# A change to a kernel

A Trainium2 kernel in raw Bass. Each change is traced through the code before it is run; then its result is given, and at the end why.

## The inputs

From the reference program:

~~~python
D_MODEL = 2048
BATCH = 1
SEQ = 256
DEPTH = 1
DEC_BATCH = 8
DEC_SEQ = 4
PAST_LEN = 2048
PAGE_SIZE = 128
D_MIX = D_MODEL
D_MLSTM = D_MIX // 2
N_HEADS = 4
HEAD_DIM = D_MLSTM // N_HEADS
D_CONV = D_MIX - D_MLSTM
CONV_WIDTH = 31
D_FF = 5632
CHUNK = 64
EPS = 1e-6
FFN_RES = 0.5
D_IN = 4 * D_MLSTM + 2 * D_CONV + 2 * N_HEADS
kernel_name = "hymba_mlstm_conformerconv_macaron_step"
_drawn_inputs = setup_inputs
def setup_inputs(seed: int = 0) -> dict:
    key = jax.random.key(seed)
    ks = iter(jax.random.split(key, 40))
    nrm = lambda shape, s: jax.random.normal(next(ks), shape, jnp.float32) * s
    gain = lambda shape: 1.0 + nrm(shape, 0.05)
    Lr = DEPTH
    b_f = jnp.broadcast_to(jnp.linspace(3.0, 6.0, N_HEADS, dtype=jnp.float32), (Lr, N_HEADS)) + nrm((Lr, N_HEADS), 0.01)
    return {
        "x_prompt": nrm((BATCH, SEQ, D_MODEL), 1.0),
        "x_sample": nrm((DEC_BATCH, DEC_SEQ, D_MODEL), 1.0),
        "state_mlstm_C": nrm((Lr, DEC_BATCH, N_HEADS, HEAD_DIM, HEAD_DIM), 0.1),
        "state_mlstm_n": nrm((Lr, DEC_BATCH, N_HEADS, HEAD_DIM), 0.1),
        "state_mlstm_m": nrm((Lr, DEC_BATCH, N_HEADS), 1.0),
        "state_conv": nrm((Lr, DEC_BATCH, CONV_WIDTH - 1, D_CONV), 0.5),
        "g_ffn1_pre": gain((Lr, D_MODEL)),
        "w_ffn1_gate": nrm((Lr, D_MODEL, D_FF), D_MODEL ** -0.5),
        "w_ffn1_up": nrm((Lr, D_MODEL, D_FF), D_MODEL ** -0.5),
        "w_ffn1_down": nrm((Lr, D_FF, D_MODEL), D_FF ** -0.5),
        "g_ffn1_post": gain((Lr, D_MODEL)),
        "g_mix_pre": gain((Lr, D_MODEL)),
        "w_in": nrm((Lr, D_MODEL, D_IN), D_MODEL ** -0.5),
        "b_igate": nrm((Lr, N_HEADS), 0.1),
        "b_fgate": b_f,
        "w_dw": nrm((Lr, CONV_WIDTH, D_CONV), CONV_WIDTH ** -0.5),
        "b_dw": nrm((Lr, D_CONV), 0.02),
        "g_conv_ln": gain((Lr, D_CONV)),
        "b_conv_ln": nrm((Lr, D_CONV), 0.02),
        "w_out": nrm((Lr, D_MIX, D_MODEL), D_MIX ** -0.5),
        "g_mix_post": gain((Lr, D_MODEL)),
        "g_ffn2_pre": gain((Lr, D_MODEL)),
        "w_ffn2_gate": nrm((Lr, D_MODEL, D_FF), D_MODEL ** -0.5),
        "w_ffn2_up": nrm((Lr, D_MODEL, D_FF), D_MODEL ** -0.5),
        "w_ffn2_down": nrm((Lr, D_FF, D_MODEL), D_FF ** -0.5),
        "g_ffn2_post": gain((Lr, D_MODEL)),
    }
def setup_inputs(seed=0):
    import zlib
    import numpy as np
    out = dict(_drawn_inputs(seed))
    spreads = {}
    factors = {'b_dw': 3.473, 'b_conv_ln': 7.614, 'g_ffn2_post': 3.455}
    for name, (base, spread) in spreads.items():
        noise = np.random.default_rng([zlib.crc32(name.encode()), seed]).standard_normal(out[name].shape)
        drawn = base * np.exp(spread * noise) if base else spread * noise
        out[name] = __import__('jax').numpy.asarray(drawn.astype(out[name].dtype))
    for name, factor in factors.items():
        out[name] = (out[name] * factor).astype(out[name].dtype)
    return out
~~~

## The kernel

This version passes the check below. Parts that the changes do not touch are left out, as marked.

~~~python
from contextlib import ExitStack
import concourse.bass as bass
import concourse.mybir as mybir
import numpy as np
F32 = mybir.dt.float32
F32R = mybir.dt.float32r
ALU = mybir.AluOpType
ACT = mybir.ActivationFunctionType
AX_X = mybir.AxisListType.X
P = 128
D_MODEL = 2048
D_FF = 5632
SEQ = 256
NB, NT = 8, 4
NS = NB * NT
TOK = SEQ + NS
H, DH = 4, 256
DC = DH // P
D_MLSTM = H * DH
D_CONV = D_MODEL - D_MLSTM
TAPS = 31
HIST = TAPS - 1
EPS = 1e-6
XC = D_MODEL // P
# ... lines 25 to 52 left out
GAINS = ("g_ffn1_pre", "g_ffn1_post", "g_mix_pre", "g_mix_post", "g_ffn2_pre", "g_ffn2_post")
V_TAP = len(GAINS) * XC
V_BDW = V_TAP + CC * TAPS
V_GLN = V_BDW + CC
V_BLN = V_GLN + CC
VEC = V_BLN + CC
R_BM, R_EM, R_WI, R_GK, ROWS = 0, TOK, 2 * TOK, 2 * TOK + NS, 3 * TOK + NS
PADT = 1 + SEQ + NB * (1 + NT)
UP_W = HIST + SEQ + NB * (HIST + NT)
DEC_AT = HIST + SEQ
DEC_W = HIST + NT
# ... lines 64 to 77 left out
Q_GROUP = 4
PAR = NB // Q_GROUP
COPIES = P // NS
UNIT = PAR * NT
# ... lines 82 to 120 left out
        self.eng, self.sem, self.base, self.k, self.i, self.per = eng, sem, 0, 0, None, 0
# ... lines 122 to 130 left out
def hybrid_layer_kernel(nc, stream, x_in, vecs, gate_w, gate_vec, c_in, n_in, conv_in,
                        y_out, cp_out, np_out, cs_out, ns_out, m_out, conv_out):
    with ExitStack() as ctx:
        def sb(name, shape, dt=F32):
            return ctx.enter_context(nc.sbuf_tensor(name, shape, dt))
        def sem(name):
            return ctx.enter_context(nc.semaphore(name))
# ... lines 138 to 142 left out
        vec = sb("vec", [P, VEC])
# ... lines 144 to 205 left out
        vm = place("vm", [P, PAR, DH], F32R, vm_at)
# ... lines 207 to 212 left out
        late_c = place("late_c", [P, H, DC, DH], F32, vm_at)
        upad_at = arena[0]
        upad = place("upad", [P, 2, UP_W])
        prod_at = arena[0]
        prod = place("prod", [P, NT, NB, TAPS])
        lnb = place("lnb", [P, 7, TOK], F32, upad_at)
        assert upad_at + 4 * 7 * TOK <= arena[0]
        mask4 = place("mask4", [P, P // UNIT, PAR], F32, prod_at)
        rows = place("rows", [H, R_GK], F32, prod_at)
        both = place("both", [NS + H, SEQ + P], F32, prod_at + 4 * R_GK)
        assert prod_at + 4 * (R_GK + SEQ + P) <= arena[0]
        n0 = place("n0", [P, H, DC, NB])
        nns = place("nns", [P, H, DC, NB])
        nnp = place("nnp", [P, H, DC])
        nred = place("nred", [P, DC, NB])
        ntmp = place("ntmp", [P, DC, NB])
        mask = place("mask", [P, PAR])
        side = place("side", [P, 2, 2])
        colv = place("colv", [P, 2, H])
        qwn = place("qwn", [P, DC, NS])
        cap = place("cap", [P, NS])
        turn = place("turn", [P, 2])
        sel = place("sel", [P, NS + H])
        gv = place("gv", [H, 2 + NB])
        mout = place("mout", [H, 1 + NB])
        assert arena[0] <= nc.sbuf_usable_end, (arena, nc.sbuf_usable_end)
        rowc, rowg = both[0:H, :], both[NS:NS + H, :]
        def squares(h):
            flat = prod[:, :, :, :].rearrange("p t b k -> p (t b k)") if h < H - 1 else bc[:, 0, :]
            return flat[:, 0:(VBLOCKS + DBLOCKS) * NS].rearrange("p (q a) -> p q a", a=NS)
        key_squares = qkvo[:, 2, :, :].rearrange("p c t -> p (c t)")[:, 0:DC * SEQ].rearrange("p (q a) -> p q a", a=NS)
        def over(blocks, n):
            per = SEQ // NS
            return blocks[:, per * n:per * (n + 1), :].rearrange("p q a -> p (q a)")
        def in_order(t, n):
            return t[:, :, n, :, :].rearrange("p i c a -> p c i a")
        def natural(t):
            return t.rearrange("p (c i a) -> p c i a", c=DC, a=NS)
        def by_token(blocks):
            return blocks.rearrange("(n j) b h i a -> (j b) n h i a", j=P // NS)
        ysum = rpost
        own = bass.AP(ident, 0, [[P, P], [OWN_STEP, Q_GROUP], [1, UNIT]])
        qct = sq[:, :, :].rearrange("p a t -> p (a t)")[:, 0:DH]
# ... lines 256 to 261 stand in the diff
        gain_landed, first_landed, first_hi, first_lo = (sem("gain_landed"), sem("first_landed"), sem("first_hi"),
                                                         sem("first_lo"))
        vec_landed, small_landed = sem("vec_landed"), sem("small_landed")
        gates_landed, gates_scaled = sem("gates_landed"), sem("gates_scaled")
        sel_zero, sel_ready = sem("sel_zero"), sem("sel_ready")
        gates_part, gates_kept, gates_done, gates_read = (sem("gates_part"), sem("gates_kept"), sem("gates_done"),
                                                          sem("gates_read"))
        hi_ready = sem("hi_ready")
        lo_ready = [sem(f"lo_ready{s}") for s in range(SLOTS)]
        piece_done = sem("piece_done")
        tile_evicted = sem("tile_evicted")
        consts_ready = sem("consts_ready")
        x_hi, x_ready, x_new = sem("x_hi"), sem("x_ready"), sem("x_new")
        sq_ready, ssq_added, ssq_clear, sq_rest = sem("sq_ready"), sem("ssq_added"), sem("ssq_clear"), sem("sq_rest")
        xsq_ready, xsq_sum, t_ready = sem("xsq_ready"), sem("xsq_sum"), sem("t_ready")
        norm_sum, norm_sd = sem("norm_sum"), sem("norm_sd")
        norm_fac, norm_row, rstd_ready, rpost_ready = (sem("norm_fac"), sem("norm_row"), sem("rstd_ready"),
                                                       sem("rpost_ready"))
        y_scaled, y_new, y_pool, pool_t = sem("y_scaled"), sem("y_new"), sem("y_pool"), sem("pool_t")
        sig_ready, gated, h_f32, h_hi, h_ready = (sem("sig_ready"), sem("gated"), sem("h_f32"),
                                                  sem("h_hi"), sem("h_ready"))
        dve_chain, pool_chain = sem("dve_chain"), sem("pool_chain")
        pads_ready, gf_ready, az_ready, e_ready, ln_ready = (sem("pads_ready"), sem("gf_ready"), sem("az_ready"),
                                                             sem("e_ready"), sem("ln_ready"))
        args_ready, rows_ready, m_ready = sem("args_ready"), sem("rows_ready"), sem("m_ready")
        rows_stored, bc_landed = sem("rows_stored"), [sem(f"bc_landed{n}") for n in range(2)]
        both_zero, colT_done, col_ready = sem("both_zero"), sem("colT_done"), sem("col_ready")
        hist_landed, sigb_ready, u_ready = sem("hist_landed"), sem("sigb_ready"), sem("u_ready")
        tap_chain, red_ready, prod_ready = sem("tap_chain"), sem("red_ready"), sem("prod_ready")
        conv_done, ysum_added = sem("conv_done"), sem("ysum_added")
        w_exp, w_ready, wz_ready, mask_ready = sem("w_exp"), sem("w_ready"), sem("wz_ready"), sem("mask_ready")
        dec_hi, dec_lo, vm_ready = sem("dec_hi"), sem("dec_lo"), sem("vm_ready")
        keys4_ready, dec_stored, dec_landed = sem("keys4_ready"), sem("dec_stored"), sem("dec_landed")
        qw_ready, den_ready = sem("qw_ready"), sem("den_ready")
        qc_done, qc_evicted, cu_done, cu_evicted = (sem("qc_done"), sem("qc_evicted"), sem("cu_done"),
                                                    sem("cu_evicted"))
        sc_done, st_ready, num_done, rden_ready, ro_ready = (sem("sc_done"), sem("st_ready"), sem("num_done"),
                                                             sem("rden_ready"), sem("ro_ready"))
        osig_ready, hm_ready, hm_hi, mix_ready, kg_ready = (
            sem("osig_ready"), sem("hm_ready"), sem("hm_hi"), sem("mix_ready"), sem("kg_ready"))
        c_landed, out_stored, small_stored = sem("c_landed"), sem("out_stored"), sem("small_stored")
        m_stored, conv_stored, cs_stored, cp_stored = (sem("m_stored"), sem("conv_stored"), sem("cs_stored"),
                                                       sem("cp_stored"))
        ln_sum, ln_cent, ln_sq, ln_pair, ln_sqsum = (sem("ln_sum"), sem("ln_cent"), sem("ln_sq"), sem("ln_pair"),
                                                     sem("ln_sqsum"))
        ln_var, ln_sd, ln_t, ln_sig, ln_silu, ln_hi, conv_ready = (
            sem("ln_var"), sem("ln_sd"), sem("ln_t"), sem("ln_sig"), sem("ln_silu"), sem("ln_hi"), sem("conv_ready"))
        out0_done = sem("out0_done")
# ... lines 310 to 315 stand in the diff
        turn_ready, sums_ready = sem("turn_ready"), sem("sums_ready")
        v_turned, v_stored, v_landed = sem("v_turned"), sem("v_stored"), sem("v_landed")
        k_turned, k_stored, late_landed = sem("k_turned"), sem("k_stored"), sem("late_landed")
        late_done, late_copied = sem("late_done"), sem("late_copied")
        block = ctx.enter_context(nc.Block())
        def gain(name, c):
            k = GAINS.index(name) * XC + c
            return vec[:, k:k + 1]
        def padded(row, k):
            if k == 0:
                return row[:, 1:1 + SEQ]
            return row[:, 1 + SEQ:PADT].rearrange("h (b t) -> h b t", b=NB)[:, :, 1:1 + NT]
        def resets(row):
            return row[:, 1 + SEQ:PADT].rearrange("h (b t) -> h b t", b=NB)[:, :, 0:1]
        def compact(row, k):
            if k == 0:
                return row[:, 0:SEQ]
            return row[:, SEQ:TOK].rearrange("h (b t) -> h b t", b=NB)
        def copied(ap):
            return ap.rearrange("p (g u) -> p g u", g=Q_GROUP).unsqueeze(2).broadcast_to([ap.shape[0], Q_GROUP, COPIES, UNIT])
        def in_copies(ap):
            return ap.rearrange("p (g j u) -> p g j u", g=Q_GROUP, j=COPIES)
        def gated_head(h, e):
            return qkvo[:, 3, e, :] if h < H - 1 else bank[5 + e][:, 0:TOK]
        g_f, g_az, g_e, g_arg, g_wi = (gt[:, k, :] for k in range(5))
        def conv_a(h, j):
            return scr[:, j if h == 0 else 0, :]
        def conv_b(h, j):
            return scr[:, 5 + j if h == 0 else 1, :]
        def conv_sig(h, j):
            return scr[:, 2 + j if h == 0 else 2, :]
        def up_prompt(j, n, off=0):
            return upad[:, j, off:off + n]
        def up_dec(j, n, off=0):
            return upad[:, j, DEC_AT:UP_W].rearrange("p (b w) -> p b w", b=NB)[:, :, off:off + n]
        @block.sync
        def _(sp):
            def x_group(n):
                a, b = X_GROUPS[n]
                sp.dma_start(x[:, a:b, :], x_in[:, a:b, :]).then_inc(x_landed[n], 16)
            sp.dma_start(vec[:, 0:XC], vecs[:, 0:XC]).then_inc(gain_landed, 16)
            sp.dma_start(raw[:, 0, 0:FIRST * P], stream[0][:, 0:FIRST * P]).then_inc(first_landed, 16)
            x_group(1)
            sp.dma_start(raw[:, 0, FIRST * P:PIECE], stream[0][:, FIRST * P:PIECE]).then_inc(landed[0], 16)
# ... lines 360 to 370 left out
            sp.dma_start(vec[:, XC:VEC], vecs[:, XC:VEC]).then_inc(vec_landed, 16)
# ... lines 372 to 377 left out
            def decode_rows(h):
# ... lines 379 to 381 left out
                for q in range(Q_GROUP):
                    rows_of = turned_d[h][UNIT * q:UNIT * (q + 1), :, :].rearrange("u i x -> u (i x)")
                    sp.dma_start(dec[NS * q:NS * (q + 1), :, :, :, :].rearrange("p i n c a -> p (i n c a)"),
                                 rows_of.unsqueeze(0).broadcast_to([COPIES, UNIT, 2 * DH])).then_inc(dec_landed, 16)
# ... lines 386 to 428 left out
        def _(pe):
# ... lines 430 to 513 left out
            def post_norm(stage, banks):
# ... lines 515 to 523 left out
                for b in banks:
                    for c, lo in enumerate(BLOCKS):
                        mm = pe.transpose(bank[b][:, lo:lo + P], nfac[:, c:c + 1].broadcast_to([P, P]), ident[:, :])
# ... lines 527 to 596 left out
            def scores(h):
                pe.wait_ge(tile_evicted, tile_of(h, "q1") + 1)
                pe.wait_ge(keys4_ready, h + 1)
                if h:
                    pe.wait_ge(cu_evicted, NB * h)
# ... lines 602 to 612 left out
            def query_memory(h):
                pe.wait_ge(c_landed, 16 * (h + 1))
                pe.wait_ge(qw_ready, h + 1)
                pe.wait_ge(tap_chain, 2 * TAPS * (h + 1))
                if h == H - 1:
                    pe.wait_ge(ln_t, CC)
                for r in range(NB // Q_GROUP):
                    for c in range(DC):
                        for j in range(Q_GROUP):
                            mm = pe.matmul(bank[4][NS * j:NS * (j + 1), 0:DH], qw[:, c, r, :],
                                           C[:, PAR * j + r, c, :], start=(r + c == 0),
# ... lines 624 to 633 left out
            def attend(h):
# ... lines 635 to 637 left out
                if h:
                    pe.wait_ge(cu_evicted, NB * h)
# ... lines 640 to 648 left out
            def update_memory(h, n):
                if n:
                    pe.wait_ge(cu_evicted, NB * h + Q_GROUP)
                else:
                    pe.wait_ge(den_ready, h + 1)
                    pe.wait_ge(qc_evicted, h + 1)
                    pe.wait_ge(vm_ready, PAR * (h + 1))
                    if h < H - 1:
                        pe.wait_ge(heads_kept, DC * (h + 1))
                    else:
                        pe.wait_ge(mix_ready, DC * H)
# ... lines 660 to 666 left out
            def prompt_memory(h):
# ... lines 668 to 673 left out
                for c in range(DC):
                    for t in range(2):
                        of_head = slice(h * P, (h + 1) * P)
                        mm = pe.matmul(out[:, c * DH:(c + 1) * DH], late_kv[:, 1, c, t, of_head],
                                       late_kv[:, 0, :, t, of_head], start=(t == 0), stop=(t == 1))
# ... lines 679 to 732 left out
            for n in range(4 * early):
# ... lines 734 to 737 left out
                if j == 0:
                    piece_start(OUT_P + p, 0, None)
                    pe.wait_ge(mix_ready, early)
# ... lines 741 to 756 left out
            pe.wait_ge(mix_ready, 2 * H)
# ... lines 758 to 784 left out
        def _(act):
            def split_hi(g, per=0, i=None):
# ... lines 787 to 791 left out
                act.activation(whi[:, g % SLOTS, :], raw[:, g % SLOTS, :], ACT.Copy).then_inc(hi_ready, 1)
# ... lines 793 to 802 left out
            def early_operands(pre, post):
                act.activation(scr[:, 0, :], x[:, 0, :], ACT.Copy, scale=gain(pre, 0)).then_inc(old_first, 1)
                act.activation(y[:, 1, :], y[:, 1, :], ACT.Copy, scale=gain(post, 1)).then_inc(y_second, 1)
            def x_operands(g, pre, stage, splits):
                n_new, n_x = (XC - 2) * stage, XC * (stage + 1)
                act.wait_ge(norm_row, 2 * stage + 2)
                act.activation(rpost[:, :], bank[5][:, 0:TOK], ACT.Copy).then_inc(rpost_ready, 1)
                for c in range(1, XC):
# ... lines 811 to 813 left out
                    if c == 1:
                        act.wait_ge(x_ready, n_x + 1)
                        act.activation(x[:, 0, :], bank[6][:, 0:TOK], ACT.Copy).then_inc(x_first, 1)
# ... lines 817 to 820 left out
                    act.activation(xh[:, c, :], x[:, c, :], ACT.Copy, scale=gain(pre, c)).then_inc(x_hi, 1)
# ... lines 822 to 825 left out
            def first_operands():
# ... lines 827 to 829 left out
                def high(c):
                    group = [a <= c < b for a, b in X_GROUPS].index(True)
                    act.wait_ge(x_landed[group], 16)
                    act.activation(xh[:, c, :], x[:, c, :], ACT.Copy, scale=gain("g_ffn1_pre", c)).then_inc(x_hi, 1)
# ... lines 834 to 836 left out
                act.activation(whi[:, 0, 0:FIRST * P], raw[:, 0, 0:FIRST * P], ACT.Copy).then_inc(first_hi, 1)
# ... lines 838 to 841 left out
                act.activation(whi[:, 0, FIRST * P:PIECE], raw[:, 0, FIRST * P:PIECE], ACT.Copy).then_inc(hi_ready, 1)
                act.wait_ge(half_landed, 16)
                act.activation(whi[:, 1, 0:HALF], raw[:, 1, 0:HALF], ACT.Copy).then_inc(half_hi, 1)
                act.wait_ge(landed[1], 16)
                act.activation(whi[:, 1, HALF:PIECE], raw[:, 1, HALF:PIECE], ACT.Copy).then_inc(hi_ready, 1)
# ... lines 847 to 855 left out
            def ffn(g, T, f_from, sq_from, norm_at):
                for half, n in enumerate(FF_HALVES):
                    def gate_up(i, T, f, k, before, after):
# ... lines 859 to 867 left out
                        act.activation(hh[:, k, :], scr[:, 4, :], ACT.Copy).then_inc(h_hi, 1)
# ... lines 869 to 902 left out
            def down_body(g, T, tiles, n, per, i, half, sq_from, d0, norm_at):
                t = 0
                for p in range(per):
                    split_hi(g + p + LOOK, per, i)
                    if (p + 1) * CH >= (t + 1) * n:
                        if half == 1:
# ... lines 909 to 924 left out
                            if norm_at == 5:
                                act.activation(y[:, c, :], src, ACT.Copy, scale=gain("g_ffn2_post", c))\
                                   .then_inc(y_scaled, 1)
                            elif c == XC - 1:
                                act.activation(y[:, c, :], src, ACT.Copy).then_inc(tile_evicted, 1)
# ... lines 930 to 981 left out
            def spread_rows(h):
                act.dma_start(bc[:, h % 2, :], row_copy[h:h + 1, :].broadcast_to([P, ROWS])).then_inc(bc_landed[h % 2], 16)
            def head_part(h, k):
# ... lines 985 to 987 left out
                if h >= 2 and k == 0:
                    act.wait_ge(cu_evicted, NB * (h - 1))
# ... lines 990 to 998 left out
                        act.wait_ge(wz_ready, 1)
                    else:
                        act.wait_ge(st_ready, h)
                    act.wait_ge(bc_landed[h % 2], 16 * (h // 2 + 1))
                    act.activation(wt[:, 0:SEQ], bc[:, h % 2, R_BM:R_BM + SEQ], ACT.Exp, bias=col[:, 0, h:h + 1])
                    act.activation(wt[:, SEQ:SEQ + P], bc[:, h % 2, R_BM + P:R_BM + SEQ], ACT.Exp, bias=col[:, 2, h:h + 1])
                    act.wait_ge(cap_added, h + 1)
                    act.activation(wt[:, SEQ + P:SEQ + P + NS], wt[:, SEQ + P:SEQ + P + NS], ACT.Exp,
                                   bias=col[:, 4, h:h + 1]).then_inc(w_exp, 1)
                if k == 8:
                    act.wait_ge(tile_evicted, tile_of(h, "v1") + 1)
                    if h:
                        act.wait_ge(sc_done, h)
                    for c in range(DC):
                        last = act.activation(in_copies(keys4[:, c, :]), copied(qkvo[:, 1, c, SEQ:TOK]), ACT.Copy)
                    last.then_inc(keys4_ready, 1)
                if k == 9 + ROWS_LATER[h]:
                    act.wait_ge(v_turned, h + 1)
                    store_decode(h)
                if k == 10 + ROWS_LATER[h]:
                    store_squares(turned_v, h, squares(h), v_stored)
                if k == 13 + ROWS_LATER[h]:
                    act.wait_ge(dec_landed, 64 * (h + 1))
                    act.wait_ge(colv_ready, 1)
                    act.wait_ge(turn_ready, 2)
                    if h:
                        act.wait_ge(cu_done, NB * h)
                        act.wait_ge(qc_evicted, h)
                    act.activation(natural(vs[:, :]), in_order(dec, 0), ACT.Copy, scale=turn[:, 1:2])
                    act.activation(natural(both4[:, 0, :]), in_order(dec, 0), ACT.Copy, scale=colv[:, 1, h:h + 1])                       .then_inc(dec_hi, 1)
                    act.activation(natural(both4[:, 1, :]), in_order(dec, 1), ACT.Copy, scale=side[:, 1, 0:1])
                    act.wait_ge(dec_hi, 2 * h + 1)
                    act.activation(in_order(dec, 0), in_order(dec, 0), ACT.Copy, scale=colv[:, 0, h:h + 1])
                    act.activation(in_order(dec, 1), in_order(dec, 1), ACT.Copy, scale=side[:, 0, 0:1]).then_inc(dec_hi, 1)
                if k == 19:
                    act.wait_ge(k_turned, h + 1)
                    store_squares(turned_k, h, key_squares, k_stored)
                if k == 15 + ROWS_LATER[h]:
                    act.wait_ge(dec_lo, h + 1)
                    act.wait_ge(mask_ready, 1)
                    for r in range(PAR):
                        act.activation(vm[:, r, :], both4[:, 0, :].bitcast(F32), ACT.Copy, scale=mask[:, r:r + 1])\
                           .then_inc(vm_ready, 1)
                if k == 16 + LATE[h] and h < H - 1:
# ... lines 1043 to 1048 stand in the diff
            def gate_part(h, o):
                if o in (2, 4):
                    e = o // 2 - 1
                    act.wait_ge(tile_evicted, tile_of(h, f"o{e}") + 1)
                    if h:
                        act.wait_ge(mix_ready, 2 * h)
                    elif e == 0:
                        act.wait_ge(u_ready, 3)
                    act.activation(qkvo[:, 3, e, :], scr[:, 3, :], ACT.Sigmoid).then_inc(osig_ready, 1)
                if o in ((7, 7) if h == H - 1 else (5, 7)):
                    for e in (0, 1) if h == H - 1 else ((o - 5) // 2,):
                        act.wait_ge(hm_ready, 2 * h + e + 1)
                        act.activation(mh[:, h * DC + e, :], gated_head(h, e), ACT.Copy).then_inc(hm_hi, 1)
            def ln_part(p):
                if p == MIX - 6:
                    act.wait_ge(conv_stored, 16 * H)
                    act.wait_ge(u_ready, 2 * H)
                    act.wait_ge(ln_cent, 1)
                    act.activation(lnb[:, 0:4, :], yc[:, 0:4, :], ACT.Square).then_inc(ln_sq, 1)
                    act.wait_ge(ln_cent, 2)
                    act.activation(lnb[:, 4:7, :], yc[:, 4:7, :], ACT.Square).then_inc(ln_sq, 1)
                    act.activation(scr[:, 0, :], yc[:, 7, :], ACT.Square).then_inc(ln_sq, 1)
                if p == MIX - 3:
                    act.wait_ge(ln_var, 1)
                    act.activation(scr[:, 2, :], scr[:, 1, :], ACT.Sqrt).then_inc(ln_sd, 1)
                if p in (MIX - 2, MIX - 1):
                    for c in range(4 * (p - MIX + 2), 4 * (p - MIX + 3)):
                        act.wait_ge(ln_t, c + 1)
                        out = lnb[:, c, :] if c < 7 else scr[:, 0, :]
                        act.activation(out, yc[:, c, :], ACT.Sigmoid, bias=vec[:, V_BLN + c:V_BLN + c + 1])\
                           .then_inc(ln_sig, 1)
                if p in (MIX + 1, MIX + 2):
                    n = p - MIX - 1
                    act.wait_ge(piece_done, OUT_P)
                    act.wait_ge(ln_silu, 4 * (n + 1))
                    act.activation(xh[:, 4 * n:4 * n + 4, :], yc[:, 4 * n:4 * n + 4, :], ACT.Copy).then_inc(ln_hi, 1)
            for p in range(MIX_FROM, MIX + 8):
                split_hi(HEAD_P + p + LOOK)
                if p == MIX_FROM:
                    load_table(2, ACT.Sqrt)
                    act.wait_ge(gates_part, 1)
                    act.activation(scr[:, 4, :], bank[7][:, 0:TOK], ACT.Copy).then_inc(gates_kept, 1)
                    pre_root(2)
                    load_table(7, ACT.Exp)
                if p == 9:
                    gate_logs()
                if p == 12:
# ... lines 1096 to 1098 left out
                    act.dma_start(m_out[:, 0:NT], mout[:, 0:NT]).then_inc(m_stored, 16)
                    act.dma_start(m_out[:, NT:1 + NB], mout[:, NT:1 + NB]).then_inc(m_stored, 16)
# ... lines 1101 to 1105 left out
            def out_squares(t, first, i):
                act.wait_ge(tile_evicted, at(OUT_T + t + 1, 4, i))
                act.wait_ge(ssq_added, at(SQ_BUFS + XC - 1 + t - 1, 4, i))
                if first:
                    act.wait_ge(mix_ready, 2 * H)
# ... lines 1111 to 1129 left out
            act.activation(y[:, XC - 1, :], last, ACT.Copy).then_inc(tile_evicted, 1)
# ... lines 1131 to 1137 left out
            def store_memory(h):
                act.wait_ge(late_done, h + 1)
                act.activation(late_c[:, h, :, :].rearrange("p c e -> p (c e)"), bank[LATE_BANK[h]][:, :], ACT.Copy)\
# ... lines 1141 to 1144 left out
            act.activation(rpost[:, :], bank[5][:, 0:TOK], ACT.Copy).then_inc(rpost_ready, 1)
# ... lines 1146 to 1148 left out
        def _(dve):
# ... lines 1150 to 1196 left out
            def residual(g, stage, T, post, pre):
# ... lines 1198 to 1200 left out
                dve.scalar_tensor_tensor(out=t, in0=y[:, 0, :], scalar=gain(post, 0), in1=bank[4][:, 0:TOK],
                                         op0=ALU.mult, op1=ALU.mult).then_inc(t_ready, 1)
                dve.wait_ge(t_ready, n_t + 1)
# ... lines 1204 to 1207 left out
                dve.tensor_tensor(t, t, x[:, 0, :], ALU.add).then_inc(t_ready, 1)
                dve.wait_ge(t_ready, n_t + 2)
                dve.scalar_tensor_tensor(out=xl[:, 0, :], in0=t, scalar=gain(pre, 0), in1=xh[:, 0, :].bitcast(F32),
                                         op0=ALU.mult, op1=ALU.subtract).then_inc(x_ready, 1)
                for m, c in enumerate(range(2, XC)):
# ... lines 1213 to 1222 left out
                    dve.scalar_tensor_tensor(out=t, in0=y[:, c, :], scalar=gain(post, c), in1=bank[4][:, 0:TOK],
                                             op0=ALU.mult, op1=ALU.mult).then_inc(t_ready, 1)
                    dve.wait_ge(t_ready, n_t + m + 3)
# ... lines 1226 to 1231 left out
            def last_residual():
                dve.wait_ge(norm_row, 5)
                dve.wait_ge(y_scaled, LAST_GROUPS[-1][1])
                for n, (a, b) in enumerate(LAST_GROUPS):
# ... lines 1236 to 1238 left out
                    row = bank[4][:, 0:TOK].unsqueeze(1).broadcast_to([P, b - a, TOK])
# ... lines 1240 to 1351 left out
            dve.wait_ge(small_landed, 32)
# ... lines 1353 to 1387 left out
            link(dve.tensor_tensor_scan(mrun[:, :], lfm[:, :], igp[:, :], 0.0, ALU.add, ALU.max))
            for k in range(2):
                dve.tensor_tensor(compact(rows[:, R_BM:R_BM + TOK], k), padded(b_run, k), padded(mrun, k), ALU.subtract)
            dve.wait_ge(both_zero, 1)
            dve.tensor_tensor(rowc[:, 0:SEQ], padded(igp, 0), padded(b_run, 0), ALU.subtract)
            link(dve.tensor_tensor(g_e[:, 0:NS].rearrange("h (b t) -> h b t", b=NB), padded(igp, 1), padded(b_run, 1),
                                   ALU.subtract))
            dve.tensor_copy(in_copies(rowc[:, SEQ:SEQ + P]), copied(g_e[:, 0:NS]))
            link(dve.tensor_tensor(bm_dec, padded(b_run, 1), padded(mrun, 1), ALU.subtract))
            dve.tensor_tensor(g_arg[:, 0:NS].rearrange("h (b t) -> h b t", b=NB), g_e[:, 0:NS].rearrange("h (b t) -> h b t", b=NB),
                              bm_dec[:, :, NT - 1:NT].broadcast_to([H, NB, NT]), ALU.add)
            dve.tensor_tensor(g_wi[:, 0:NS].rearrange("h (b t) -> h b t", b=NB), bm_dec,
                              m0.broadcast_to([H, NB, NT]), ALU.add).then_inc(args_ready, 1)
            dve.tensor_copy(mout[:, 0:1], mrun[:, SEQ:SEQ + 1])
            dve.tensor_copy(mout[:, 1:1 + NB].rearrange("h (b t) -> h b t", t=1),
                            padded(mrun, 1)[:, :, NT - 1:NT]).then_inc(m_ready, 1)
            dve.wait_ge(cap_ready, 1)
            dve.tensor_reduce(ntmp[:, 0, 0:Q_GROUP], own, AX_X, ALU.add)
            link(dve.tensor_reduce(turn[:, 1:2], cap[:, :], AX_X, ALU.max))
            dve.tensor_reduce(turn[:, 0:1], ntmp[:, 0, 0:Q_GROUP], AX_X, ALU.add).then_inc(turn_ready, 1)
            dve.tensor_scalar(turn[:, 1:2], turn[:, 1:2], 0.0, None, ALU.is_ge).then_inc(turn_ready, 1)
            dve.wait_ge(low_ready, 2)
            dve.tensor_reduce(side[:, 0, 0:1], low16[:, :], AX_X, ALU.add)
            link(dve.tensor_reduce(side[:, 0, 1:2], low8[:, :], AX_X, ALU.add))
            dve.tensor_scalar(side[:, 1, :], side[:, 0, :], -2.0, 1.0, ALU.mult, ALU.add).then_inc(side_ready, 1)
            def tap(h, j, k):
                n = 2 * TAPS * h + 2 * k + j
                w = vec[:, V_TAP + (2 * h + j) * TAPS + k:V_TAP + (2 * h + j) * TAPS + k + 1]
                acc = bank[4][:, j * SEQ:(j + 1) * SEQ]
                out = acc if k < TAPS - 1 else yc[:, 2 * h + j, 0:SEQ]
                if k == 0:
                    b = vec[:, V_BDW + 2 * h + j:V_BDW + 2 * h + j + 1]
                    ins = dve.tensor_scalar(out, up_prompt(j, SEQ), w, b, ALU.mult, ALU.add)
                else:
                    dve.wait_ge(tap_chain, n - 1)
                    ins = dve.scalar_tensor_tensor(out=out, in0=up_prompt(j, SEQ, k), scalar=w, in1=acc,
                                                   op0=ALU.mult, op1=ALU.add)
                ins.then_inc(tap_chain, 1)
            def conv_decode(h):
                dve.wait_ge(v_stored, 64 * min(h + 1, H - 1))
                dve.wait_ge(dec_stored, 64 * min(h + 1, H - 1))
                for j in range(2):
                    n = 2 * h + j
                    if n:
# ... lines 1432 to 1437 stand in the diff
                    dve.tensor_reduce(y_dec, prod[:, :, :, :], AX_X, ALU.add).then_inc(red_ready, 1)
                for j in range(2):
                    n = 2 * h + j
                    dve.wait_ge(red_ready, n + 1)
                    dve.wait_ge(tap_chain, 2 * TAPS * (h + 1))
                    dve.tensor_scalar(yc[:, n, SEQ:TOK], yc[:, n, SEQ:TOK], vec[:, V_BDW + n:V_BDW + n + 1], None, ALU.add)\
                       .then_inc(conv_done, 1)
            def conv_part(h, c):
                if c == TAPS_FROM[h]:
                    dve.wait_ge(u_ready, 2 * h + 2)
                    dve.wait_ge(args_ready, 1)
                    if h:
                        dve.wait_ge(cu_evicted, NB * h)
                first = TAP_PAIRS[h] * (c - TAPS_FROM[h])
                if 0 <= first < TAPS:
                    for k in range(first, min(first + TAP_PAIRS[h], TAPS)):
                        for j in range(2):
                            tap(h, j, k)
                if h == H - 1 and c == TAPS_FROM[h] + -(-TAPS // TAP_PAIRS[h]):
                    conv_decode(h)
            def head_part(h, k):
                late = LATE[h] > 0
                if k == 7 and h == 0:
                    dve.wait_ge(colT_done, 1)
                    dve.tensor_copy(col[:, :, :].rearrange("p k h -> p (k h)"), bank[7][:, 0:6 * H])\
                       .then_inc(col_ready, 1)
                    dve.wait_ge(col_ready, 1)
                    dve.wait_ge(side_ready, 1)
                    for n in range(2):
                        last = dve.tensor_scalar(colv[:, n, :], col[:, 5, :], side[:, n, 1:2], None, ALU.mult)
                    last.then_inc(colv_ready, 1)
                if k == 8:
                    if h == 0:
                        dve.wait_ge(rows_stored, 48)
                    else:
                        dve.wait_ge(v_stored, 64 * h)
                        dve.wait_ge(dec_stored, 64 * h)
                    dve.wait_ge(tile_evicted, tile_of(h, "v1") + 1)
                    for c in range(DC):
                        dve.transpose(out=over(squares(h), c), in_=qkvo[:, 2, c, 0:SEQ])
                    for n in range(2):
                        for c in range(DC):
                            last = dve.transpose(out=squares(h)[:, VBLOCKS + DC * n + c, :], in_=qkvo[:, 2 - n, c, SEQ:TOK])
                    last.then_inc(v_turned, 1)
                if k == 18:
                    dve.wait_ge(kg_ready, h + 1)
                    dve.wait_ge(v_turned, h + 1)
                    for c in range(DC):
                        last = dve.transpose(out=over(key_squares, c), in_=scr[:, 5 + c, 0:SEQ])
                    last.then_inc(k_turned, 1)
                if k == 12:
                    dve.wait_ge(tile_evicted, tile_of(h, "q1") + 1)
                    dve.wait_ge(bc_landed[h % 2], 16 * (h // 2 + 1))
                    if h:
                        dve.wait_ge(num_done, 3 * h)
                    def of_turn(t, r):
                        return t.rearrange("p c (g r t) -> p c r g t", r=PAR, t=NT)[:, :, r, :, :]
                    for r in range(PAR):
                        w = bc[:, h % 2, R_WI:R_GK].unsqueeze(1).broadcast_to([P, DC, NS])
# ... lines 1497 to 1504 stand in the diff
                    dve.tensor_tensor(qwn[:, 0, :], qwn[:, 0, :], qwn[:, 1, :], ALU.add).then_inc(qw_ready, 1)
                if k == 13:
                    dve.wait_ge(sc_done, h + 1)
                    dve.wait_ge(w_ready, h + 1)
                    if h:
                        dve.wait_ge(num_done, 3 * h)
                        dve.wait_ge(ro_ready, 2 * h)
                    n = SEQ + P
                    dve.tensor_tensor(st[:, 0:n], bank[7][:, 0:n], wt[:, 0:n], ALU.mult)
                    again = bank[5][:, 0:P + NS]
                    link(dve.tensor_tensor(again, bank[7][:, SEQ:n + NS], wt[:, SEQ:n + NS], ALU.mult))
                    dve.tensor_tensor(st[:, n:n + NS].rearrange("p (g u) -> p g u", g=Q_GROUP),
                                      again[:, P:P + NS].rearrange("p (g u) -> p g u", g=Q_GROUP), own, ALU.add).then_inc(st_ready, 1)
                    dve.tensor_tensor(scr[:, 4, P:SEQ], again[:, 0:P], st[:, P:SEQ], ALU.add)
                    dve.tensor_tensor(scr[:, 4, SEQ:TOK], again[:, P:P + NS], qwn[:, 0, :], ALU.add)\
                       .then_inc(sums_ready, 1)
                if k == (16 if late else 15):
                    dve.wait_ge(qc_done, h + 1)
                    dve.wait_ge(dec_hi, 2 * h + 1)
                    dve.wait_ge(turn_ready, 2)
                    dve.scalar_tensor_tensor(out=qct[:, :], in0=bank[4][:, 0:DH], scalar=turn[:, 0:1], in1=vs[:, :],
                                             op0=ALU.mult, op1=ALU.add).then_inc(qc_evicted, 1)
                if k == 14 and h < H - 1:
                    conv_decode(h)
                if k == 15:
                    dve.wait_ge(num_done, 3 * h + 1)
                    den = bank[7][:, 0:TOK]
                    link(dve.scalar_tensor_tensor(out=scr[:, 4, :], in0=den, scalar=-1.0,
                                                  in1=bc[:, h % 2, R_EM:R_EM + TOK], op0=ALU.mult, op1=ALU.max))
                    dve.tensor_tensor(scr[:, 4, :], den, scr[:, 4, :], ALU.max).then_inc(den_ready, 1)
                if k == (16 if h == 0 else 15):
                    dve.wait_ge(den_ready, h + 1)
                    dve.reciprocal(scr[:, 4, :], scr[:, 4, :]).then_inc(rden_ready, 1)
                first = k - 17 - LATE[h]
                for n in range(4 * first, 4 * first + 4) if 0 <= first < 2 else ():
                    dve.wait_ge(cu_done, NB * h + n + 1)
                    b = UPDATE_ORDER[n]
                    src = bank[UPDATE_BANK[b // PAR]][:, :]
                    Cb = C[:, b, :, :].rearrange("p c e -> p (c e)")
                    g_st = bc[:, h % 2, R_WI + b * NT + NT - 1:R_WI + (b + 1) * NT]
                    dve.scalar_tensor_tensor(out=Cb, in0=Cb, scalar=g_st, in1=src, op0=ALU.mult,
                                             op1=ALU.add).then_inc(cu_evicted, 1)
                if k == (22 if late else 19):
                    new_normaliser(h)
            def new_normaliser(h):
                dve.wait_ge(kg_ready, h + 1)
                dve.tensor_reduce(nnp[:, h, :], scr[:, 5:7, 0:SEQ], AX_X, ALU.add)
                g_st = bc[:, h % 2, R_WI:R_GK].rearrange("p (b t) -> p b t", b=NB)[:, :, NT - 1:NT]
                for c in range(DC):
                    dve.tensor_tensor(ntmp[:, c, :], n0[:, h, c, :], g_st.rearrange("p b t -> p (b t)"), ALU.mult)
# ... lines 1555 to 1557 left out
            def gate_part(h, o):
# ... lines 1559 to 1569 left out
                if o in ((7,) if late else (6, 8)):
                    for e in (0, 1) if late else (o // 2 - 3,):
                        dve.wait_ge(hm_hi, 2 * h + e + 1)
                        dve.tensor_tensor(ml[:, h * DC + e, :], gated_head(h, e),
                                          mh[:, h * DC + e, :].bitcast(F32), ALU.subtract).then_inc(mix_ready, 1)
            def ln_part(p):
                mean = bank[4][:, 0:TOK]
                if p == MIX - 7:
                    dve.wait_ge(ln_sum, 1)
                    for n in range(2):
                        dve.scalar_tensor_tensor(out=yc[:, 4 * n:4 * n + 4, :],
                                                 in0=mean.unsqueeze(1).broadcast_to([P, 4, TOK]), scalar=-1.0 / D_CONV,
# ... lines 1582 to 1593 left out
                if p == MIX - 2:
                    dve.wait_ge(ln_sd, 1)
                    link(dve.reciprocal(mean, scr[:, 2, :]))
                    for c in range(CC):
                        dve.scalar_tensor_tensor(out=yc[:, c, :], in0=yc[:, c, :],
                                                 scalar=vec[:, V_GLN + c:V_GLN + c + 1], in1=mean,
                                                 op0=ALU.mult, op1=ALU.mult).then_inc(ln_t, 1)
                if p in (MIX - 1, MIX):
                    for c in range(4 * (p - MIX + 1), 4 * (p - MIX + 2)):
                        dve.wait_ge(ln_sig, c + 1)
                        sig = lnb[:, c, :] if c < 7 else scr[:, 0, :]
                        dve.scalar_tensor_tensor(out=yc[:, c, :], in0=yc[:, c, :],
                                                 scalar=vec[:, V_BLN + c:V_BLN + c + 1], in1=sig,
# ... lines 1607 to 1654 left out
        def _(pool):
# ... lines 1656 to 1670 left out
            def ffn(g, T, f_from, stage, k):
                for half, n in enumerate(FF_HALVES):
# ... lines 1673 to 1680 left out
                    if half == 0:
                        if stage == 0:
# ... lines 1683 to 1685 left out
                            pool.tensor_tensor(gwt[:, :, :], gwt[:, :, :], vec[:, mix_gain:mix_gain + XC].unsqueeze(2)
                                               .broadcast_to([P, XC, GATE_M]), ALU.mult).then_inc(gates_scaled, 1)
# ... lines 1688 to 1733 left out
            pool.dma_start(gv[:, :], gate_vec).then_inc(small_landed, 16)
            pool.dma_start(n0[:, :, :, :], n_in).then_inc(small_landed, 16)
# ... lines 1736 to 1745 left out
            pool.affine_select(out=mask4[:, :, :], in_=mask4[:, :, :], compare_op=ALU.is_ge, fill=0.0, base=0,
                               pattern=[[-UNIT, P // UNIT], [-NT, PAR]], channel_multiplier=1).then_inc(pool_chain, 1)
            pool.wait_ge(pool_chain, 2)
            pool.affine_select(out=mask4[:, :, :], in_=mask4[:, :, :], compare_op=ALU.is_ge, fill=0.0, base=NT - 1,
                               pattern=[[UNIT, P // UNIT], [NT, PAR]], channel_multiplier=-1).then_inc(pads_ready, 1)
            pool.memset(both[:, :], 0.0).then_inc(both_zero, 1)
            pool.memset(ysum[:, :], 0.0)
            turns = cap[:, :].rearrange("p (g r t) -> p r g t", r=PAR, t=NT)
            pool.memset(cap[:, :], 0.0).then_inc(pool_chain, 1)
            pool.wait_ge(pool_chain, 3)
            for n, (cm, step) in enumerate(((1, 0), (-1, 1))):
                for r in range(PAR):
                    for lo, hi, at0 in ((0, 3, UNIT), (3, 4, NS * 3 - OWN_STEP * 3)):
                        last = pool.affine_select(out=turns[:, r, lo:hi, :], in_=turns[:, r, lo:hi, :],
                                                  compare_op=ALU.is_ge, fill=-3.0e38,
                                                  base=-cm * (at0 + NT * r + OWN_STEP * lo),
                                                  pattern=[[-cm * OWN_STEP, hi - lo], [step, NT]], channel_multiplier=cm)
# ... lines 1763 to 1778 left out
            def conv_part(h, c):
                for j in ((0, 1) if c == 11 else ()) if h == 0 else {7 if h == 1 else 5: (0,), 9: (1,)}.get(c, ()):
# ... lines 1781 to 1787 left out
                    pool.tensor_tensor(up_dec(j, NT, HIST), a[:, SEQ:TOK].rearrange("p (b t) -> p b t", b=NB),
                                       sig[:, SEQ:TOK].rearrange("p (b t) -> p b t", b=NB), ALU.mult)\
                        .then_inc(u_ready, 1)
                if c == (KEYS_AT[h] + 15 - CONV_AT[h] if h < H - 1 else TAPS_FROM[h] + -(-TAPS // TAP_PAIRS[h]) + 1):
# ... lines 1792 to 1859 left out
            for n, (a, b) in enumerate(LAST_POOL):
                row = rpost[:, :].unsqueeze(1).broadcast_to([P, b - a, TOK])
# ... lines 1862 to 1883 left out
def kernel(**inputs):
# ... lines 1885 to 1907 left out
    vecs = np.concatenate(
        [col(a[g][0]) for g in GAINS]
        + [a["w_dw"][0].T.reshape(CC, P, TAPS).transpose(1, 0, 2).reshape(P, CC * TAPS)]
# ... lines 1911 to 1930 left out
    conv_new = conv[:, HIST:].reshape(D_CONV, NB, DEC_W)[:, :, NT:]
    return (y[:SEQ].reshape(1, SEQ, D_MODEL), y[SEQ:].reshape(NB, NT, D_MODEL),
# ... lines 1933 to 1940 left out
~~~

## The check

Each version is built for the chip and then run in the instruction-level simulator with its race detector on. The run must end, and the outputs must be finite and agree with the reference within bounds. A version can fail by a data race, a semaphore race, a deadlock, NaN or inf, wrong values, a read of memory that it has not written, or a refusal by the build. The simulator fills memory that was never written with NaN and refuses most reads of bytes that still belong to an earlier tile.

## Change 1, to the kernel above

~~~diff
--- before.py
+++ after.py
@@ -256,6 +256,8 @@
         keys4 = cpr[:, 0, :].rearrange("p (c m) -> p c m", c=DC)
         psum = ctx.enter_context(nc.psum_tensor("bank", [P, 8, 512], F32))
         bank = [psum[:, i, :] for i in range(8)]
+        n0_bank = bank[6][:, TOK:TOK + DC * NB]
+        taps_bank = bank[6][:, TOK + DC * NB:TOK + DC * (NB + TAPS)]
         landed = [sem(f"piece_landed{s}") for s in range(SLOTS)]
         x_landed = [sem(f"x_landed{n}") for n in range(len(X_GROUPS))]
         half_landed, half_hi, half_lo = sem("half_landed"), sem("half_hi"), sem("half_lo")
@@ -310,6 +312,7 @@
         old_first, y_second, x_first, x_second = (sem("old_first"), sem("y_second"), sem("x_first"),
                                                   sem("x_second"))
         nn_ready = sem("nn_ready")
+        spare_ready = sem("spare_ready")
         cap_ready, cap_added = sem("cap_ready"), sem("cap_added")
         low_ready, side_ready, colv_ready = sem("low_ready"), sem("side_ready"), sem("colv_ready")
         heads_kept, dec_sums = sem("heads_kept"), sem("dec_sums")
@@ -1043,6 +1046,16 @@
                     for e in range(DC):
                         act.wait_ge(num_done, 3 * h + 2 + e)
                         act.activation(heads[:, DC * h + e, :], bank[5 + e][:, 0:TOK], ACT.Copy).then_inc(heads_kept, 1)
+                if k == 11:
+                    act.wait_ge(t_ready, 2 * XC)
+                    act.wait_ge(small_landed, 32)
+                    if h:
+                        act.wait_ge(mix_ready, 2 * h)
+                        act.wait_ge(cu_evicted, NB * h)
+                    act.activation(n0_bank, n0[:, h, :, :].rearrange("p c b -> p (c b)"), ACT.Copy).then_inc(spare_ready, 1)
+                    if h < H - 1:
+                        of_head = V_TAP + DC * h * TAPS
+                        act.activation(taps_bank, vec[:, of_head:of_head + DC * TAPS], ACT.Copy).then_inc(spare_ready, 1)
                 if k == 20 + LATE[h]:
                     act.wait_ge(cu_evicted, NB * (h + 1))
                     act.dma_start(cs_out[h], C[:, :, :, :]).then_inc(cs_stored, 16)
@@ -1432,6 +1445,9 @@
                         dve.wait_ge(red_ready, n)
                     windows = bass.AP(upad, j * UP_W + DEC_AT, [[2 * UP_W, P], [1, NT], [DEC_W, NB], [1, TAPS]])
                     taps = bass.AP(vec, V_TAP + n * TAPS, [[VEC, P], [0, NT], [0, NB], [1, TAPS]])
+                    if h < H - 1:
+                        dve.wait_ge(spare_ready, 2 * (h + 1))
+                        taps = taps_bank[:, j * TAPS:(j + 1) * TAPS].unsqueeze(1).unsqueeze(1).broadcast_to([P, NT, NB, TAPS])
                     dve.tensor_tensor(prod[:, :, :, :], windows, taps, ALU.mult).then_inc(prod_ready, 1)
                     dve.wait_ge(prod_ready, n + 1)
                     y_dec = yc[:, n, SEQ:TOK].rearrange("p (b t) -> p t b", t=NT)
@@ -1497,8 +1513,9 @@
                         last = dve.tensor_tensor(of_turn(qw[:, :, r, :], r), of_turn(qkvo[:, 0, :, SEQ:TOK], r),
                                                  of_turn(w, r), ALU.mult)
                     link(last)
+                    dve.wait_ge(spare_ready, 2 * h + 1)
                     for r in range(PAR):
-                        old = n0[:, h, :, :].rearrange("p c (g r) -> p c r g", r=PAR)[:, :, r, :].unsqueeze(3)\
+                        old = n0_bank.rearrange("p (c b) -> p c b", c=DC).rearrange("p c (g r) -> p c r g", r=PAR)[:, :, r, :].unsqueeze(3)\
                             .broadcast_to([P, DC, Q_GROUP, NT])
                         last = dve.tensor_tensor(of_turn(qwn[:, :, :], r), of_turn(qw[:, :, r, :], r), old, ALU.mult)
                     link(last)
~~~

### Trace

1. The diff, hunk by hunk.
 - Hunk 1: names two views of `bank[6]`, `n0_bank` and `taps_bank`, above column TOK.
 - Hunk 2: adds semaphore `spare_ready`.
 - Hunk 3: ACT `head_part` at `k == 11` copies `n0[:, h]` and, for h < 3, the taps of head h from `vec` into bank 6, after waits on `t_ready`, `small_landed`, `mix_ready` and `cu_evicted`.
 - Hunk 4: `conv_decode(h)` for h < 3 waits `spare_ready` and reads taps from bank 6 instead of `vec`.
 - Hunk 5: DVE `k == 12` waits `spare_ready` and reads the old normaliser from bank 6 instead of `n0`.

2. Geometry. TOK = 256 + 32 = 288 and DC * NB = 16, so `n0_bank` is columns 288 to 304. `taps_bank` runs from 304 to 288 + 2 * 39 = 366, which is 62 columns = DC * TAPS. Both lie below 512 and do not overlap. No SBUF is added.

3. Shapes. `n0[:, h, :, :]` gives [128, 16]. The reader splits it as (c b), then b as (g r) with r = 2 and g = 4, and broadcasts over t, giving [128, 2, 4, 4]; `of_turn` gives the same. `V_TAP + DC * h * TAPS` starts at block n = 2h, and `j * TAPS` selects n = 2h + j, the block that the old `V_TAP + n * TAPS` chose. For h = 1, j = 1 this is block 3 both ways. The values are the same.

4. Operand legality. Each ACT copy writes fp32 to PSUM, which ScalarE may do. Each DVE instruction now has one PSUM input: `windows` and `qw` stay in SBUF. The Trainium skill's PSUM page says two PSUM tensor inputs would misread; there is only one. This closes.

5. Semaphore counts. ACT increments twice for h = 0, 1, 2 and once for h = 3: totals 2, 4, 6, 7. The `k == 12` waits are `2 * h + 1` = 1, 3, 5, 7. The `conv_decode` waits are `2 * (h + 1)` = 2, 4, 6. Only ACT increments, and its queue is strict FIFO, so each value names one copy. Head 3 keeps the `vec` operand. No count is missing.

6. Sources. `n0` and `gv` arrive by two pool DMAs, each adding 16 to `small_landed`, and ACT waits 32. `vec[:, XC:VEC]` arrives under `vec_landed`; ACT already uses post gains from it before the mix, and its wait is in lines left out. `t_ready` through a residual advances from n_t by 2 + 14 = 16, shown by `n_t + 1`, `n_t + 2` and `n_t + m + 3`. Whether 2 * XC = 32 is reached before the mix depends on the base n_t, set in a line left out (1198 to 1200). `n_x = XC * (stage + 1)` shows that x_ready has such a base of 16; for `t_ready` the printed lines leave it open.

7. Can ACT block at `k == 11` for h > 0? It waits `cu_evicted` NB * h and `mix_ready` 2 * h. `scores(h)` on PE waits the same `cu_evicted` value, and DVE `conv_part` waits it at TAPS_FROM[h]. `gate_part(h, 2)` on ACT also waits `mix_ready` 2 * h. The exact interleaving constants are left out; no cycle follows from the printed lines.

8. Overwriting. Memory updates fill `bank[UPDATE_BANK[...]][:, :]`, all 512 columns; the table is left out, but the wait on `heads_kept` suggests banks 5 and 6 are among them. The ACT rewrite for head h waits `cu_evicted` 8h, so head h - 1 has been read out. In the other direction, `update_memory(h, 0)` waits `den_ready` h + 1, incremented on DVE at k = 15. `conv_decode(h)` at k = 14 waits `prod_ready` n + 1 after each product, so both tap reads are complete before that increment. The `k == 12` reads are followed by `link(last)`. The bytes are safe against the updates.

9. Do the numerator matmuls damage the new columns? ACT reads `bank[5 + e][:, 0:TOK]` after `num_done` 3h + 2 + e, so e = 1 is written by PE into bank 6, columns 0 to 288. A `first_mm` clears bits and not data, over the bank. Columns 288 to 366 keep their values, so bytewise nothing is lost.

10. Bytes are not the whole rule. The Trainium skill's PSUM page says that two engines on one bank and quadrant at once raise a collision even at disjoint columns, and that the guard must be by bank. The question is who orders the tap reads against PE's writes of the same bank 6. All 128 partitions are involved on both sides.

11. DVE order for head 0: `k == 13` increments `st_ready` to 1 and then `sums_ready` to 1. At `k == 14`, `conv_decode(0)` waits `spare_ready` 2 and reads `taps_bank` for j = 0, waits `prod_ready` 1, reduces, waits `red_ready` 1, and reads `taps_bank` again for j = 1. Each product covers 4 * 8 * 31 = 992 elements per partition, and a reduction of equal length sits between the two reads.

12. PE order for head 0: PE uses the scores that `st_ready` publishes, first for the denominator (bank 7, `num_done` 1); `attend` then produces bank 5 (`num_done` 2) and bank 6 (`num_done` 3). Its printed wait is `cu_evicted` NB * h, for h > 0. Neither this nor `st_ready` or `sums_ready` follows `conv_decode`: both increments precede it on DVE. `den_ready` does follow it, but on PE only `update_memory` is printed as waiting on it. Lines 635 to 637 and 640 to 648 are left out; the diff touches none of them, and before the change `conv_decode` had no business with bank 6.

13. The reverse order is absent too. `conv_decode` waits `v_stored`, `dec_stored`, `red_ready` and `spare_ready`; none shows that `num_done` 3 has been reached. DVE first waits on head 0's `num_done` at k = 15, after both tap reads. Head 1 repeats this with `spare_ready` 4 and `num_done` 6, head 2 with 6 and 9. No printed wait orders ACT's `heads` read of bank 6 after `num_done` 3h + 3 against the j = 1 tap read either.

14. The other new accesses to bank 6. The `k == 12` read comes before `st_ready` in DVE order and is linked, so a PE that waits for `st_ready` comes after it. The ACT writes at k = 11 precede it through `spare_ready`, and `mix_ready` 2h keeps them off DVE's use of the old bank. The tap copy is the second ACT write; `conv_decode` awaits its completion and no printed wait of `attend` does, so it too might meet `attend` if ACT lags.

15. Weighing. Values, counts and byte ownership hold. The fault found is that `conv_decode` reads bank 6 from DVE while `attend` writes it from PE, with no printed ordering either way, for heads 0 to 2. A PSUM bank conflict is the forecast. Doubt remains over the omitted waits in `attend` and over a race detector that might compare bytes only; the base of `t_ready` is a smaller doubt.

Verdict before the run: it fails with a data race (chance of passing: 42 in 100).

### Result

The version deadlocked.

~~~text
DeadlockException: Deadlock detected!
simulate(): machine quiescent with 31 timeline(s) still parked — deadlock:
  core 0 I-11927: parked on SemWait { wait: SyncWait { sync_type: semaphore, id: 238, ant_name: Some("spare_ready"), wait_mode: sem_ge_imm, wait_value: Some(1), wait_reg: None }, receive_overhead_ns: 7 }
  core 0 I-13839: parked on SemWait { wait: SyncWait { sync_type: semaphore, id: 130, ant_name: Some("hi_ready"), wait_mode: sem_ge_imm, wait_value: Some(290), wait_reg: None }, receive_overhead_ns: 35 }
[cut]
~~~

## Trying a fix

The first printed parked wait, I-11927, wants `spare_ready` at 1: head 0's DVE wait at `k == 12`, so ACT's first copy at `k == 11` never signalled. The second, I-13839, wants `hi_ready` at 290, an ACT `split_hi` count, which fits a halted ACT. For head 0 the change puts two waits before that copy; the DVE already passes the same `small_landed` 32. The other asks `t_ready` for 2 * XC = 32. A `residual` gives 1 + 1 + 14 = 16, and likely only the stage 0 one precedes the mixer; the stage 1 one needs the mixer's output. That makes a cycle. The wait must cover the residual already run, so its count is XC. On the printed lines, dropping it might leave the copies unordered after that residual.

~~~diff
--- before.py
+++ after.py
@@ -1048,5 +1048,5 @@
                         act.activation(heads[:, DC * h + e, :], bank[5 + e][:, 0:TOK], ACT.Copy).then_inc(heads_kept, 1)
                 if k == 11:
-                    act.wait_ge(t_ready, 2 * XC)
+                    act.wait_ge(t_ready, XC)
                     act.wait_ge(small_landed, 32)
                     if h:
~~~

The stage 0 residual should leave `t_ready` at 16, so ACT can pass, make both copies and release `spare_ready` 1 and 2. The counts 1 to 7 stay as they are. A hidden fault may follow: `mix_ready` 2 * h at `k == 11` may come too early in ACT's queue for a later head, and bank 6 is still shared by `conv_decode` and `attend`, though on disjoint columns. These keep the chance moderate. Chance of passing: 70 in 100.

The patched version failed with a data race.

~~~text
PsumBankConflict: PSUM bank conflict (core 0): DVE READ(bank) and the earlier Activation WRITE(bank) both use PSUM bank 6, partitions 0-31, and nothing orders them: the earlier instruction is Activation instruction #507 and engine DVE is only synchronized with Activation instructions through #506. Two engines may not access one 2048-byte PSUM bank within the same 32-partition quadrant at the same time, reads included and whether or not their bytes overlap (here partitions 0-127 on Activation and 0-127 on DVE): the bank is one single-ported RAM per partition and the hardware does not arbitrate. On trn2 the NEFF runs to completion and NRT reports TRAINIUM_NC_ERROR_TYPE_PSUM_COLLISION (NRT_EXEC_COMPLETED_WITH_ERR, code 1004), a colliding read can return corrupted data and a colliding Activation or DVE write is mostly dropped; measured for every pairing of a PE write, an Activation read or write and a DVE read or write in one block, clean across quadrants and across banks. Order the two with a semaphore wait, or put them on different banks. (neuron-cc's scheduler fences such pairs, in a 
~~~

### A second try, on top of the first

The first fault is gone: both copies ran, and a fault that the halt had hidden now shows. The message sets a DVE read of bank 6 against Activation #507, with DVE synchronized through #506. This fits head 0's `k == 12` read of `n0_bank`: `spare_ready` 1 covers only the first copy, while the tap copy still writes the same bank at other columns. DVE must wait for both copies, 2, 4, 6, and for head 3's single one, 7. The same slip may stand in `conv_decode`: its tap reads and `attend`'s bank 6 writes have no printed order. Before head 3, `attend` should wait for `prod_ready` 2 * (h + 1), both products finished; ACT's head reads then follow through `num_done`. Waiting on DVE instead would also need `heads_kept`, a later ACT step.

~~~diff
--- before.py
+++ after.py
@@ -636,4 +636,6 @@
                     .then_inc(num_done, 1)
             def attend(h):
+                if h < H - 1:
+                    pe.wait_ge(prod_ready, 2 * (h + 1))
                 pe.wait_ge(v_landed, 16 * (h + 1))
                 pe.wait_ge(sums_ready, h + 1)
@@ -1514,5 +1516,5 @@
                                                  of_turn(w, r), ALU.mult)
                     link(last)
-                    dve.wait_ge(spare_ready, 2 * h + 1)
+                    dve.wait_ge(spare_ready, min(2 * (h + 1), 2 * H - 1))
                     for r in range(PAR):
                         old = n0_bank.rearrange("p (c b) -> p c b", c=DC).rearrange("p c (g r) -> p c r g", r=PAR)[:, :, r, :].unsqueeze(3)\
~~~

DVE now reads bank 6 after both ACT copies, and PE writes it after both tap products. The counts match: 2, 4, 6, 7 for `spare_ready` and 2, 4, 6 for `prod_ready`. The new risk is a cycle: PE stops at `attend` until `v_stored` and `dec_stored` let `conv_decode` run, and ACT must reach those stores without PE work placed after `attend`. Another unprinted user of bank 6, or a late `mix_ready`, could also show in later heads. Chance of passing: 66 in 100.

The patched version passed the check.

The run confirms the combined patch in the simulator; it was not run on a chip. The `spare_ready` hunk orders the pair that the second message reports. No message reports the pair that the `prod_ready` hunk orders, and no run tested that hunk alone. That hunk guesses that left-out lines give no such order and where `attend` writes bank 6. Placed at the head of `attend`, it also orders `attend`'s writes of other banks, which the bank rule does not ask for. The first try's sentence that dropping the `t_ready` wait might leave the copies unordered was not tested either. ACT already waits on `x_ready` in `x_operands`, and the lines that would settle it are left out.

## Why change 1 failed

A semaphore wait must be reachable without work behind it. The first message shows DVE parked on `spare_ready` 1, which ACT signals only after its wait for `t_ready` 32. With only that count changed to 16, the next run got past this point. That the missing 16 come from the residual after the mixer, which needs the parked DVE work, is inferred, since the calls of `residual` are left out. Before the change DVE read `n0` and the taps from SBUF, so nothing here waited on a residual. A chip would be harmed too: the Trainium skill's page on debugging hangs lists unsatisfiable semaphore waits as a cause of hangs.

The second fault breaks the rule of the Trainium skill's PSUM page: two engines must be kept apart by bank and quadrant, even at disjoint columns. Queue order on ACT does not help DVE, which needs a wait whose count covers every ACT write of the bank that could otherwise run beside its read.

The trace in hindsight. Step 6 counted 16 per residual and rightly said that the base is left out, but it did not weigh how many residuals come before the mix. The printed code gives signs of that. `XC * (stage + 1)` and `2 * stage + 2` number the stages. The order in `GAINS` puts only `g_ffn1_post` ahead of the mixer, and `g_mix_post` belongs after it. Step 7 then found no cycle because it examined only `cu_evicted` and `mix_ready`, for h > 0, and never head 0. Step 15 said that the counts hold, which is false of the 2 * XC, and called the base "a smaller doubt".

Step 10 had the bank rule that the second message states, and step 5 had the counts. Step 14 still let the ACT writes precede the `k == 12` read "through `spare_ready`", though the awaited value covered only the first of two. It then matched the late tap copy with `attend`, not with that read.

The pair of steps 11 to 13, tap reads against `attend`, was never reported. The patched version orders it, so its pass does not show whether left-out waits already did.

To carry over. When a change adds a wait on a counter that grows once per stage, multiply the increments per stage by the stages that finish before that point, and check that the value does not depend on work behind the wait itself. When it puts new data in a shared PSUM bank, check that every access by another engine to the same bank and quadrant, reads included, is ordered before or after the new one, and not only the accesses to the same bytes.
